# A change to a kernel

A Trainium2 kernel in raw Bass. Each change is traced through the code before it is run; then its result is given, and at the end why.

## The inputs

From the reference program:

~~~python
D_MODEL = 1024
BATCH = 1
SEQ = 512
DEPTH = 2
RET_HEADS = 4
RET_QK_DIM = 128
RET_V_DIM = 256
RET_QK_W = RET_HEADS * RET_QK_DIM
RET_V_W = RET_HEADS * RET_V_DIM
RET_CHUNK = 128
ROPE_BASE = 10000.0
POOL_WINDOWS = (2, 4, 8, 16)
POOL_GROUPS = 4
POOL_GROUP_DIM = D_MODEL // 8
POOL_W = POOL_GROUPS * POOL_GROUP_DIM
N_BRANCH = 2
IN_W = 2 * RET_QK_W + 2 * RET_V_W + POOL_W + N_BRANCH * D_MODEL
IN_SPLITS = (RET_QK_W, 2 * RET_QK_W, 2 * RET_QK_W + RET_V_W, 2 * RET_QK_W + 2 * RET_V_W,
             2 * RET_QK_W + 2 * RET_V_W + POOL_W, 2 * RET_QK_W + 2 * RET_V_W + POOL_W + D_MODEL)
N_EXPERTS = 16
N_GROUPS = 4
EXPERTS_PER_GROUP = N_EXPERTS // N_GROUPS
TOP_K = 2
D_EXPERT = D_MODEL // 2
MOE_BLOCK = 256
EPS = 1e-6
kernel_name = "hybrid_retention_pool_grouped_moe_adaln"
_drawn_inputs = setup_inputs
def setup_inputs(seed: int = 0) -> dict:
    key = jax.random.key(seed)
    ks = jax.random.split(key, 20)
    f32 = jnp.float32
    nrm = lambda k, shape, sc: jax.random.normal(k, shape, f32) * sc
    return {
        "x": nrm(ks[0], (BATCH, SEQ, D_MODEL), 1.0),
        "c": nrm(ks[1], (BATCH, D_MODEL), 1.0),
        "w_ada": nrm(ks[2], (DEPTH, D_MODEL, 6 * D_MODEL), 0.5 * D_MODEL ** -0.5),
        "b_ada": nrm(ks[3], (DEPTH, 6 * D_MODEL), 0.02),
        "norm1_g": 1.0 + nrm(ks[4], (DEPTH, D_MODEL), 0.02),
        "norm2_g": 1.0 + nrm(ks[5], (DEPTH, D_MODEL), 0.02),
        "w_in": nrm(ks[6], (DEPTH, D_MODEL, IN_W), D_MODEL ** -0.5),
        "w_ret_o": nrm(ks[7], (DEPTH, RET_V_W, D_MODEL), RET_V_W ** -0.5),
        "pool_w": nrm(ks[8], (DEPTH, POOL_GROUPS, POOL_GROUP_DIM, POOL_GROUP_DIM), POOL_GROUP_DIM ** -0.5),
        "pool_scale": 1.0 + nrm(ks[9], (DEPTH, POOL_W), 0.1),
        "w_pool_o": nrm(ks[10], (DEPTH, POOL_W, D_MODEL), POOL_W ** -0.5),
        "w_out": nrm(ks[11], (DEPTH, D_MODEL, D_MODEL), D_MODEL ** -0.5),
        "w_router": nrm(ks[12], (D_MODEL, N_EXPERTS), D_MODEL ** -0.5),
        "b_router": nrm(ks[13], (N_EXPERTS,), 0.01),
        "w_e_gate": nrm(ks[14], (DEPTH, N_EXPERTS, D_MODEL, D_EXPERT), D_MODEL ** -0.5),
        "w_e_up": nrm(ks[15], (DEPTH, N_EXPERTS, D_MODEL, D_EXPERT), D_MODEL ** -0.5),
        "w_e_down": nrm(ks[16], (DEPTH, N_EXPERTS, D_EXPERT, D_MODEL), D_EXPERT ** -0.5),
        "final_g": 1.0 + nrm(ks[17], (D_MODEL,), 0.02),
    }
def setup_inputs(seed=0):
    import zlib
    import numpy as np
    out = dict(_drawn_inputs(seed))
    spreads = {}
    factors = {}
    for name, (base, spread) in spreads.items():
        noise = np.random.default_rng([zlib.crc32(name.encode()), seed]).standard_normal(out[name].shape)
        drawn = base * np.exp(spread * noise) if base else spread * noise
        out[name] = __import__('jax').numpy.asarray(drawn.astype(out[name].dtype))
    for name, factor in factors.items():
        out[name] = (out[name] * factor).astype(out[name].dtype)
    return out
~~~

## The kernel

This version passes the check below. Parts that the changes do not touch are left out, as marked.

~~~python
from contextlib import ExitStack
import numpy as np
import concourse.bass as bass
from concourse import mybir
F32 = mybir.dt.float32
F32R = mybir.dt.float32r
I32 = mybir.dt.int32
ALU = mybir.AluOpType
ACT = mybir.ActivationFunctionType
AX = mybir.AxisListType.X
P = 128
D = 1024
T = 512
DEPTH = 2
NT = T // P
# ... lines 16 to 19 left out
NE = 16
NG = 4
EPS = 1e-6
CAP = 128
LEVELS = T // CAP
XG_SLOTS = 4
NOV = 2 * T // CAP - 1
GROUPS = [("q", 4), ("k", 4), ("v0", 4), ("v1", 4), ("u", 4), ("g0", 4), ("g1", 4), ("ap0", 4), ("ar0", 4),
# ... lines 28 to 33 left out
MIX = sum(n for _, n in GROUPS)
EXP = 12
PROD = MIX + EXP * NE
NADA = 12
ADA_PIECES = 4
RAW_SLOTS = 8
W_SLOTS = 4
PRE = 4 * ADA_PIECES
RAW_MIX = MIX + NADA * ADA_PIECES
# ... lines 43 to 91 left out
def constants():
# ... lines 93 to 101 left out
    put("iota", np.tile(i, (P, 1)))
    diag, diag0, off = np.zeros((P, 4, P)), np.zeros((P, 4, 16)), np.zeros((P, 4, 16))
    for g, w in enumerate(WINDOWS):
        a = np.zeros((2 * P, 2 * P))
        for s in range(2 * P):
            lo = max(s + 1 - w, 0)
# ... lines 108 to 130 left out
def build(nc, w, x_in, c_in, consts, rotary, ada_rows, pool_w, pool_scale, final_g, out):
    mod = nc.dram_tensor("mod_rows", (DEPTH * NADA, 512), F32, kind="Internal").ap()
    x_state = nc.dram_tensor("x_state", (P, NT * D), F32, kind="Internal").ap()
    h_rows = nc.dram_tensor("h_rows", (2 * T, D), F32, kind="Internal").ap()
    y_rows = nc.dram_tensor("y_rows", (2 * T, D), F32, kind="Internal").ap()
    h_tiles = h_rows.rearrange("(j t p) d -> t p j d", j=2, t=NT)
    y_tiles = y_rows.rearrange("(j t p) d -> t p j d", j=2, t=NT)
    with ExitStack() as ctx:
        def sem(name):
            return ctx.enter_context(nc.semaphore(name))
# ... lines 141 to 145 left out
        def sb(name, shape, dtype, offset):
            return nc.alloc_sbuf_tensor_at(name, shape, dtype, offset=offset)
# ... lines 148 to 154 left out
        A = region(32)
        q_rot = sb("q_rot", [P, NT, 512], F32, A)
        k_rot = sb("k_rot", [P, NT, 512], F32, A + 8192)
        qT = sb("qT", [P, HEADS, T], F32, A + 16384)
        kT = sb("kT", [P, HEADS, T], F32, A + 24576)
        yT_hi = sb("yT_hi", [P, 8, T], F32R, A)
        yT_lo = sb("yT_lo", [P, 8, T], F32R, A + 16384)
        xgT_hi = sb("xgT_hi", [P, 2, D], F32R, A + 8192)
        xgT_lo = sb("xgT_lo", [P, 2, D], F32R, A + 16384)
        hid = sb("hid", [P, 512], F32, A + 24576)
        hidT_hi = sb("hidT_hi", [P, 512], F32R, A + 26624)
        hidT_lo = sb("hidT_lo", [P, 512], F32R, A + 28672)
        y_pair = sb("y_pair", [P, NT, 2, D], F32, A)
        cond_wide = sb("cond_wide", [P, 8, P], F32, A)
        first_rows = sb("first_rows", [1, 4, 2, 512], F32, A + 4096)
        o_hot = sb("o_hot", [P, 8, P], F32, A)
        o_x = sb("o_x", [P, D], F32, A + 4096)
        o_xT = sb("o_xT", [P, 8, P], F32, A + 8192)
        o_w = sb("o_w", [P, 1024], F32, A + 12288)
        o_sig = sb("o_sig", [P, 2, 256], F32, A + 16384)
        o_hid = sb("o_hid", [P, 512], F32, A + 18432)
        o_hidT = sb("o_hidT", [P, 4, P], F32, A + 20480)
        hot = sb("hot", [P, 2, NT, P], F32R, A + 24576)
        B = region(16)
        y = sb("y", [P, NT, D], F32, B)
        ypT_hi = sb("ypT_hi", [P, 4, T], F32R, B)
        ypT_lo = sb("ypT_lo", [P, 4, T], F32R, B + 8192)
        y_out = sb("y_out", [P, 2, D], F32, B)
        squares = sb("squares", [P, D], F32, B)
        o_y = sb("o_y", [P, D], F32, B + 8192)
        C = region(16)
        x = sb("x", [P, NT, D], F32, C)
# ... lines 187 to 189 left out
        merged = sb("merged", [P, 2, NT, 512], F32, C)
        Dr = region(11)
        scores = sb("scores", [P, 2, T], F32, Dr)
        kv_sum = sb("kv_sum", [P, 3, DV], F32, Dr + 4096)
# ... lines 194 to 199 stand in the diff
        scale_row = sb("scale_row", [P, D], F32, region(4))
        gate_row = sb("gate_row", [P, D], F32, region(4))
        ada_acc = sb("ada_acc", [P, 2, 512], F32, region(4))
        ada_add = sb("ada_add", [P, 2, P], F32, region(1))
# ... lines 204 to 209 left out
        def small(name, n, dtype=F32):
            return sb(name, [P, n], dtype, region(((n * 4 + 63) // 64) * 64 / 1024))
        router_at = B + 8192
        def router_small(name, n, dtype=F32):
            nonlocal router_at
            router_at += (n * 4 + 63) // 64 * 64
            return sb(name, [P, n], dtype, router_at - (n * 4 + 63) // 64 * 64)
        pscale = small("pscale", 4)
        cond = small("cond", 8)
        cond_raw = small("cond_raw", 8)
        ones_r = small("ones_r", P, F32R)
        y_ss = small("y_ss", 16)
        y_std = small("y_std", 16)
        y_rs = small("y_rs", 16)
        x_ss = small("x_ss", 4)
        x_ss0 = small("x_ss0", 4)
        x_ms0 = small("x_ms0", 4)
        x_std = small("x_std", 4)
        x_rs = small("x_rs", 4)
        lg = router_small("lg", 64)
        probs = router_small("probs", 64)
        s4 = router_small("s4", 16)
        s4b = router_small("s4b", 16)
        rt = router_small("rt", 128)
        pairs = router_small("pairs", 96)
        lg_parts = router_small("lg_parts", T)
        r1 = router_small("r1", 4)
        top = router_small("top", 8)
# ... lines 238 to 244 stand in the diff
        slotf = small("slotf", 8)
        posk = router_small("posk", 8)
        hotid = router_small("hotid", 128, F32R)
        ovt = router_small("ovt", 16 * NOV)
        ovt2 = router_small("ovt2", 16 * NOV)
# ... lines 250 to 256 stand in the diff
        o_idx = small("o_idx", 1, I32)
        o_idx_any = small("o_idx_any", 1, I32)
        assert at <= 229344 and router_at <= B + 16384
        def k(name):
            o, n = CONST_AT[name]
            return const[:, o:o + n]
        ps = ctx.enter_context(nc.psum_tensor("ps", [P, 8, 512], F32))
# ... lines 264 to 286 left out
        h_ready = sem("h_ready")
# ... lines 288 to 314 left out
        row_stored = [sem(f"row_stored{i}") for i in range(2)]
        h_half = sem("h_half")
        logits_ready = sem("logits_ready")
        parts_ready = sem("parts_ready")
        parts_copied = sem("parts_copied")
        max_off = sem("max_off")
# ... lines 321 to 326 stand in the diff
        gathered = [sem(f"gathered{i}") for i in range(XG_SLOTS)]
        xgT_ready = sem("xgT_ready")
        xgT_hi_ready = sem("xgT_hi_ready")
        xgT_lo_ready = sem("xgT_lo_ready")
# ... lines 331 to 336 left out
        slots_ready = sem("slots_ready")
# ... lines 338 to 357 left out
        def apart(eng):
            eng.sem_inc(steps, 1)
        @block.sync
        def _(sp):
            def load(piece, s, used):
                sp.wait_ge(raw_used, used)
                if piece in UNUSED:
                    sp.sem_inc(landed[s], 16)
                    return
                sp.dma_start(raw[:, s], w[bass.ds(piece, 1)].rearrange("o p n -> (o p) n")).then_inc(landed[s], 16)
# ... lines 368 to 377 left out
            for t in range(NT):
                sp.dma_start(x[:, t], x_in[:, t * D:(t + 1) * D]).then_inc(x_landed[t], 16)
            for piece in range(PRE, PRE + RAW_SLOTS):
                first_load(piece)
            for l in range(DEPTH):
# ... lines 383 to 387 left out
                for i in (1, 0):
                    if i:
                        sp.wait_ge(w_used, w_done(l, MIX - 1))
# ... lines 391 to 413 left out
        def _(act):
            act.sem_inc(state_ready, 3)
            act.dma_start(cond_raw[:], c_in).then_inc(c_landed, 16)
            act.dma_start(first_rows[:].rearrange("p a b n -> p (a b n)"),
                          ada_rows[0:4].rearrange("a n -> (a n)").unsqueeze(0)).then_inc(first_rows_landed, 16)
# ... lines 419 to 428 left out
            def row_deviations(t):
                act.activation(squares[:], x[:, t], ACT.Square, accum_out=x_ss[:, t:t + 1])
                act.drain()
                act.activation(x_std[:, t:t + 1], x_ss[:, t:t + 1], ACT.Sqrt, bias=k("eps"),
                               scale=1.0 / D).then_inc(x_std_ready, 1)
# ... lines 434 to 438 left out
            def second_half_deviation(t):
                act.activation(squares[:, 512:1024], x[:, t, 512:1024], ACT.Square, accum_out=x_ss[:, t:t + 1])
                act.drain()
                act.activation(x_std[:, t:t + 1], x_ss[:, t:t + 1], ACT.Sqrt, bias=x_ms0[:, t:t + 1],
                               scale=1.0 / D).then_inc(x_std_ready, 1)
            def second_norm_copy(l, t):
                for j in range(2):
                    n = 2 * t + j
                    act.wait_ge(unit_ready, unit_value(l, "h2", n))
# ... lines 448 to 530 left out
            def during(l, name, j):
                if name == "q":
                    copy_rows(l, "q", j)
                elif name in ("v0", "v1"):
                    which, dst = ("q", qT) if name == "v0" else ("k", kT)
                    act.wait_ge(unit_ready, unit_value(l, which, j))
# ... lines 537 to 549 left out
            def expert(l, e):
# ... lines 551 to 554 left out
                def hi_e(n):
# ... lines 556 to 558 left out
                    else:
                        turn = (PRE + RAW_MIX + r) // RAW_SLOTS + (1 if r < RAW_SLOTS else 0)
                        act.wait_ge(landed[r % RAW_SLOTS], l * LANDS + 16 * turn)
                    act.wait_ge(w_used, q0 + (MIX + n + 1))
                    act.activation(w_hi[:, n % W_SLOTS], expert_piece(e, n), ACT.Copy).then_inc(w_hi_ready, 1)
                def sig(half):
                    act.wait_ge(w_used, q0 + (MIX + 4 * half + 4 + W_SLOTS))
# ... lines 566 to 588 left out
            def gathered_hi(E, slot):
                for j in range(2):
                    act.wait_ge(xgT_ready, E * 2 + (j + 1 + 2))
# ... lines 592 to 596 left out
            for t in range(NT):
                act.wait_ge(x_landed[t], 16)
                row_deviations(t)
                if t == 0:
                    act.wait_ge(first_sum, 3)
                    act.activation(shift_row[:, 512:1024], ps[:, 1], ACT.Copy).then_inc(first_copied, 1)
# ... lines 603 to 609 left out
            for l in range(DEPTH):
# ... lines 611 to 640 left out
                for e in range(NE):
                    if e == NE - 1:
                        act.wait_ge(slots_ready, l + 1)
# ... lines 644 to 659 left out
                for p in range(2):
                    act.wait_ge(row_stored[p], l * 160 + 160)
# ... lines 662 to 669 left out
        def _(v):
            v.sem_inc(raw_used, 2 * RAW_SLOTS)
            v.sem_inc(y_copied, 1)
            v.sem_inc(acc_free, 4)
            v.sem_inc(unit_free, 2)
            v.sem_inc(kv_used, 2)
            v.sem_inc(y_read, 2)
            v.sem_inc(gated, 2)
# ... lines 678 to 683 left out
            v.tensor_copy(cond_wide[:], cond[:].unsqueeze(2).broadcast_to([P, 8, P])).then_inc(cond_ready, 1)
            def lo(l, q, r):
                v.wait_ge(w_hi_ready, l * PROD + (q + 1))
                v.tensor_tensor(w_lo[:, q % W_SLOTS], raw[:, r % RAW_SLOTS], w_hi[:, q % W_SLOTS],
                                ALU.subtract).then_inc(raw_used, 1)
            def ada_products(j, slot, acc):
                for i in range(2):
                    piece = raw[:, slot, 512 * i:512 * i + 512]
                    c = cond[:, 2 * j + i:2 * j + i + 1]
                    if j == 0 and i == 0:
                        one = v.tensor_scalar(ada_acc[:, acc], piece, c, None, ALU.mult)
                    else:
                        one = v.scalar_tensor_tensor(ada_acc[:, acc], piece, c, ada_acc[:, acc], ALU.mult, ALU.add)
# ... lines 697 to 700 left out
            def ada_finish(a_all, scale):
                v.wait_ge(ada_sum, a_all + 1)
                v.wait_ge(ada_add_landed, (a_all + 1) * 16)
                one = v.tensor_tensor(ada_row[:], ps[:, 7, 0:P], ada_add[:, 0], ALU.add)
                if scale:
                    v.drain()
                    one = v.scalar_tensor_tensor(ada_row[:], ada_row[:], 1.0, ada_add[:, 1], ALU.add, ALU.mult)
# ... lines 708 to 714 left out
            for half in range(2):
# ... lines 716 to 719 left out
                cols = slice(512 * half, 512 * half + 512)
                v.scalar_tensor_tensor(scale_row[:, cols], ps[:, 2 + half], 1.0, scale_row[:, cols], ALU.add, ALU.mult)
# ... lines 722 to 724 left out
            v.sem_inc(x_final, NT)
            def inverse_deviation(before, t):
                v.wait_ge(x_std_ready, before + (t + 1))
                v.reciprocal(x_rs[:, t:t + 1], x_std[:, t:t + 1])
                v.drain()
# ... lines 730 to 752 stand in the diff
            def unit_lo_half(l, name, n, dst_hi, dst_lo, t, j):
                bank = 4 + (UNIT0[name] + n) % 2
                v.wait_ge(unit_hi, l * NSPLIT + (SPLIT0[name] + n + 1))
                where = (slice(None), slice(4 * j, 4 * j + 4), slice(t * P, (t + 1) * P))
# ... lines 757 to 763 left out
            def read_group(l, g):
                name = NAMES[g]
                for t in range(NT):
                    if name in ("g0", "g1"):
# ... lines 768 to 770 left out
                        v.tensor_tensor(tmp[:, t % 2], tmp[:, t % 2], ps[:, t], ALU.mult).then_inc(acc_free, 1)
                        v.drain()
                        for j in range(2):
                            h = 2 * pair + j
                            yh = y[:, t, h * DV:(h + 1) * DV]
                            one = v.scalar_tensor_tensor(yh, yh, y_rs[:, 4 * h + t:4 * h + t + 1],
                                                         tmp[:, t % 2, j * DV:(j + 1) * DV], ALU.mult, ALU.mult)
                        one.then_inc(gated, 1)
                    elif name in ("P0", "P1"):
# ... lines 780 to 782 left out
                        v.tensor_tensor(m, m, ps[:, t], ALU.mult).then_inc(acc_free, 1)
                    elif name in ("R0", "R1"):
# ... lines 785 to 787 left out
                        v.tensor_tensor(sig_ret[:, t], sig_ret[:, t], ps[:, t], ALU.mult).then_inc(acc_free, 1)
                        v.drain()
                        v.tensor_tensor(m, m, sig_ret[:, t], ALU.add).then_inc(merged_add, 1)
            def read_output(l, half, t):
# ... lines 792 to 796 left out
                cols = slice(512 * half, 512 * half + 512)
                v.tensor_tensor(tmp[:, t % 2], ps[:, t], gate_row[:, cols], ALU.mult).then_inc(acc_free, 1)
                v.drain()
                v.tensor_tensor(x[:, t, cols], x[:, t, cols], tmp[:, t % 2], ALU.add).then_inc(x_added, 1)
            def retention_pair(l, h0):
                def mask(h):
                    v.wait_ge(score_ready, l * HEADS + (h + 1))
                    v.tensor_tensor(scores[:, h % 2].rearrange("p (n c) -> p n c", n=NT),
                                    ps[:, 4 + h % 2].rearrange("p (n c) -> p n c", n=NT),
                                    k("causal").unsqueeze(1).broadcast_to([P, NT, P]), ALU.mult).then_inc(score_masked, 1)
                def kv(h):
                    for n in range(3):
# ... lines 809 to 814 left out
                        else:
                            src = ps[:, 6, DV:2 * DV] if n == 1 else ps[:, 0, 0:DV]
                            v.scalar_tensor_tensor(kv_sum[:, n], kv_sum[:, n - 1], GAMMA_C[h], src, ALU.mult,
                                                   ALU.add).then_inc(kv_used, 1)
                        v.drain()
                def y_tiles(h, part, bank):
                    v.wait_ge(y_ready, l * 8 + (2 * h + part + 1))
                    for n in (2 * part, 2 * part + 1):
                        v.tensor_scalar(y[:, n, h * DV:(h + 1) * DV], ps[:, bank, DV * (n % 2):DV * (n % 2) + DV],
                                        k("xi")[:, h:h + 1], None, ALU.mult).then_inc(y_read, 1)
# ... lines 825 to 836 left out
            def rotary(l, name, t):
# ... lines 838 to 850 left out
                v.tensor_tensor(dst, dst, tmp[:, t % 2], ALU.add).then_inc(rot_done, 1)
# ... lines 852 to 854 left out
            def during(l, name, j):
# ... lines 856 to 868 left out
                elif name == "ar0":
                    for n in PW_UNITS[j]:
                        v.wait_ge(unit_hi, l * NSPLIT + (SPLIT0["pw"] + n + 1))
                        v.scalar_tensor_tensor(ypT_lo[:, n], ps[:, 4 + (UNIT0["pw"] + n) % 2], pscale[:, n:n + 1],
                                               ypT_hi[:, n], ALU.mult, ALU.subtract).then_inc(unit_free, 1)
# ... lines 874 to 903 left out
            def both_chosen(dst, at_expert):
                v.tensor_tensor(rt[:].rearrange("p (j n) -> p j n", j=2), hots[:].rearrange("p (j n) -> p j n", j=2),
                                at_expert.unsqueeze(1).broadcast_to([P, 2, NE * NT]), ALU.mult)
                v.drain()
                v.tensor_reduce(dst[:], rt[:].rearrange("p (s e) -> p s e", e=NE), AX, ALU.add)
                v.drain()
            def route_tokens(l):
# ... lines 911 to 913 left out
                rt3 = rt[:, 0:64].rearrange("p (t e) -> p t e", e=NE)
                rt4 = rt[:, 0:64].rearrange("p (s e) -> p s e", e=4)
# ... lines 916 to 918 left out
                hot1 = hots[:, 0:64].rearrange("p (t e) -> p t e", e=NE)
                hot2 = hots[:, 64:128].rearrange("p (t e) -> p t e", e=NE)
                def wide(a, n=NE):
                    return a.unsqueeze(2).broadcast_to([P, NT, n])
                def first_largest(dst3, src3, biggest, n, rev):
                    tt(dst3, src3, wide(biggest, n), ALU.is_equal)
                    tt(dst3, dst3, rev.unsqueeze(1).broadcast_to([P, NT, n]), ALU.mult)
                    v.tensor_reduce(r1[:], dst3, AX, ALU.max)
                    v.drain()
                    tt(dst3, dst3, wide(r1[:], n), ALU.is_equal)
                v.wait_ge(logits_ready, l + 1)
                tt(lg3, ps[:, 6, 0:64].rearrange("p (t e) -> p t e", e=NE),
                   k("br").unsqueeze(1).broadcast_to([P, NT, NE]), ALU.add)
# ... lines 932 to 935 left out
                v.tensor_tensor(pairs3[:, :, 0:3], pr4[:, :, 0:3], pr4[:, :, 1:4], ALU.add)
                v.tensor_tensor(pairs3[:, :, 3:5], pr4[:, :, 0:2], pr4[:, :, 2:4], ALU.add)
                tt(pairs3[:, :, 5:6], pr4[:, :, 0:1], pr4[:, :, 3:4], ALU.add)
# ... lines 939 to 943 left out
                group = s4b[:].unsqueeze(2).broadcast_to([P, NT * NG, 4])
                tt(rt4, pr4, group, ALU.mult)
# ... lines 946 to 948 left out
                v.scalar_tensor_tensor(rt3, hot1, -4.0, rt3, ALU.mult, ALU.add)
# ... lines 950 to 953 left out
                v.tensor_tensor(chosen[:], hots[:, 0:64], hots[:, 64:128], ALU.add).then_inc(chosen_ready, 1)
                v.tensor_tensor(r1[:], top[:, 0:4], top[:, 4:8], ALU.add)
                v.drain()
                v.reciprocal(r1[:], r1[:])
                v.drain()
                v.tensor_tensor(wts[:, 0:4], top[:, 0:4], r1[:], ALU.mult)
# ... lines 960 to 984 stand in the diff
                v.tensor_copy(ovc[:, 16:32], ovn[:])
                v.drain()
                a, b = ovc, ovd
                for s in (1, 2, 4, 8):
                    tt(b[:, 16:32], a[:, 16:32], a[:, 16 - s:32 - s], ALU.add)
                    a, b = b, a
                tt(ov_range_f[:, 0:1], ov_range_f[:, 0:1], ov_range_f[:, 1:2], ALU.add)
                tt(ovd[:, 16:32], ovc[:, 16:32], ovn[:], ALU.subtract)
# ... lines 993 to 997 left out
                block_id = k("blockid").unsqueeze(2).broadcast_to([P, NOV, NE])
                v.tensor_tensor(t3, ovd[:, 16:32].unsqueeze(1).broadcast_to([P, NOV, NE]), block_id, ALU.is_le)
                tt(t23, ovc[:, 16:32].unsqueeze(1).broadcast_to([P, NOV, NE]), block_id, ALU.is_gt)
                tt(t3, t3, t23, ALU.mult)
                tt(t3, t3, k("eid").unsqueeze(1).broadcast_to([P, NOV, NE]), ALU.mult)
# ... lines 1003 to 1023 stand in the diff
                    cols = slice(512 * j, 512 * j + 512)
                    v.tensor_tensor(xgT_lo[:, slot, cols], ps[:, 4 + j], xgT_hi[:, slot, cols],
                                    ALU.subtract).then_inc(xgT_lo_ready, 1)
            def expert(l, e):
# ... lines 1028 to 1031 left out
                def lo_e(n):
                    v.wait_ge(w_hi_ready, q0 + (MIX + n + 1))
                    v.tensor_tensor(w_lo[:, n % W_SLOTS], expert_piece(e, n), w_hi[:, n % W_SLOTS],
                                    ALU.subtract).then_inc(raw_used, 1)
                def hidden(half):
                    v.wait_ge(act_sig, E * 2 + (half + 1))
                    v.tensor_tensor(hid[:, 256 * half:256 * half + 256], tmp[:, half, 0:256], ps[:, half, 256:512],
                                    ALU.mult).then_inc(hid_ready, 1)
                def hidT(half):
                    v.wait_ge(hidT_hi_ready, E * 2 + (half + 1))
                    cols = slice(256 * half, 256 * half + 256)
                    v.tensor_tensor(hidT_lo[:, cols], ps[:, 6 + half, 0:256], hidT_hi[:, cols],
                                    ALU.subtract).then_inc(hidT_lo_ready, 1)
                def rows_out(before, half):
                    if half == 0:
                        v.wait_ge(w_used, l * PROD + (MIX + EXP * before + EXP + W_SLOTS))
                        v.wait_ge(row_stored[before % 2], l * 160 + (before // 2) * 16 + 32)
                    cols = slice(512 * half, 512 * half + 512)
                    one = v.tensor_tensor(y_out[:, before % 2, cols], ps[:, 2 + half], gate_row[:, cols], ALU.mult)
# ... lines 1051 to 1068 left out
                if not last:
                    lo_e(12)
                    gathered_lo(E + 1, 1 - odd, [0])
                    lo_e(13)
                    gathered_lo(E + 1, 1 - odd, [1])
                    lo_e(14)
                    lo_e(15)
# ... lines 1076 to 1081 stand in the diff
                    v.scalar_tensor_tensor(x[:, t], y_pair[:, t, 0], wts[:, t:t + 1], x[:, t], ALU.mult, ALU.add)
                    v.drain()
                if 1 in parts:
                    v.scalar_tensor_tensor(x[:, t], y_pair[:, t, 1], wts[:, 4 + t:5 + t], x[:, t], ALU.mult,
                                           ALU.add).then_inc(x_final, 1)
            def normed_output(t):
# ... lines 1088 to 1090 left out
                v.scalar_tensor_tensor(x[:, t], x[:, t], x_rs[:, t:t + 1], scale_row[:], ALU.mult,
                                       ALU.mult).then_inc(norm_done, 1)
            for l in range(DEPTH):
                if l == 0:
                    norm_tile(0, 0, "h1", 0)
                    lo(0, 0, RAW_OF_W[0])
                    norm_lo(0, "h1", 0)
                    for q in range(1, W_SLOTS):
                        lo(0, q, RAW_OF_W[q])
# ... lines 1100 to 1115 left out
                for q in range(LAST["O0"] + 1):
# ... lines 1117 to 1123 left out
                                read_output(l, 0, t)
                        misc(l, NAMES[g])
                    lo(l, q + W_SLOTS, RAW_OF_W[q + W_SLOTS])
                for t in range(NT):
# ... lines 1128 to 1135 stand in the diff
                        before, count = overflow_blocks(v, l)
                    expert(l, e)
                with v.If(count > 0):
                    v.wait_ge(w_used, l * PROD + (PROD + W_SLOTS))
                    apart(v)
                    with v.Fori(0, count) as slot:
                        b = slot + before
                        for j in range(2):
                            for t in range(NT):
                                one = v.tensor_scalar(o_hot[:, 4 * j + t], k("iota"), ov_base[:, 0:1],
                                                      slotf[:, 4 * j + t:4 * j + t + 1], ALU.add, ALU.is_equal)
                        v.drain()
                        v.tensor_scalar(ov_base[:], ov_base[:], float(CAP), None, ALU.add).then_inc(ov_step, 1)
                        v.wait_ge(ov_step, b * OV_STEPS + 2)
                        v.tensor_scalar(o_idx_any[:], ps[:, 6, 0:1], -1.0, 0.0, ALU.add, ALU.max)
                        v.tensor_scalar(o_idx[:], ps[:, 6, 0:1], -1.0, None, ALU.add).then_inc(ov_step, 1)
# ... lines 1152 to 1155 left out
                        for half in range(2):
                            v.tensor_tensor(o_sig[:, half], o_sig[:, half], ps[:, half, 0:256], ALU.mult)
                        v.drain()
                        for half in range(2):
                            one = v.tensor_tensor(o_hid[:, 256 * half:256 * half + 256], o_sig[:, half],
                                                  ps[:, half, 256:512], ALU.mult)
# ... lines 1162 to 1165 left out
                        v.tensor_tensor(o_y[:, 0:512], ps[:, 2], gate_row[:, 0:512], ALU.mult)
                        v.tensor_tensor(o_y[:, 512:1024], ps[:, 3], gate_row[:, 512:1024], ALU.mult).then_inc(ov_step, 1)
                        v.drain()
                v.nop()
                if l < DEPTH - 1:
                    for q in range(W_SLOTS):
                        lo(l + 1, q, RAW_OF_W[q])
# ... lines 1173 to 1179 left out
        def _(pe):
            pe.sem_inc(w_used, W_SLOTS)
            pe.sem_inc(xgT_ready, 2)
# ... lines 1183 to 1186 left out
            def product(l, g, j, t):
# ... lines 1188 to 1195 left out
                for i in range(2):
                    cols = slice(t * P, (t + 1) * P)
# ... lines 1198 to 1210 left out
            def group(l, g):
# ... lines 1212 to 1214 left out
                for j in range(n):
                    for t in range(NT):
# ... lines 1217 to 1224 left out
                        if name in ("v0", "v1") and t == 2:
                            which, src = ("q", q_rot) if name == "v0" else ("k", k_rot)
                            pe.wait_ge(rot_done, l * 8 + (4 * (which == "k") + j + 1))
                            transposes(l, which, j, src[:, j])
# ... lines 1229 to 1238 left out
            def group_tile(l, g, t):
                for j in range(GROUPS[g][1]):
                    if g == 0 and t < NT - 1 and j == 2:
                        norm_transposes(l, 0, "h1", t + 1)
                    if g == NGROUP - 1 and t >= 2 and j == 2:
                        norm_transposes(l, 1, "h2", t - 2)
# ... lines 1245 to 1251 left out
            def transposes(l, name, n, src):
                bank = unit(l, name, n)
                for i in range(4):
                    one = pe.transpose(bank[:, i * P:(i + 1) * P], src[:, i * P:(i + 1) * P], ident)
                one.then_inc(unit_ready, 1)
            def norm_transposes(l, which, name, t):
                if which == 0 or t < NT - 1:
                    pe.wait_ge(h_ready, l * 8 + (4 * which + t + 1))
                for j in range(2):
                    if which == 1 and t == NT - 1:
                        if j == 0:
# ... lines 1263 to 1269 stand in the diff
            def router_parts(l, t0, t1):
                at_wr = CONST_AT["wr"][0]
                for i in range(8):
                    if i % 4 == 0:
                        pe.wait_ge(unit_free, unit_value(l, "h2", 2 * (t1 - 1) + i // 4) + 2)
# ... lines 1275 to 1280 left out
            def retention_pair(l, h0):
                def score(h):
                    for n in range(NT):
                        cols = slice(n * P, (n + 1) * P)
                        one = pe.matmul(ps[:, 4 + h % 2, cols], kT[:, h, cols], qT[:, h, cols], start=True, stop=True)
# ... lines 1286 to 1325 left out
            def misc(l, name):
                if name == "u":
# ... lines 1328 to 1330 left out
                    for g in range(4):
# ... lines 1332 to 1337 left out
                                          skip_group_check=True)
                            a, b = 16 if t == 0 else 0, P if t == NT - 1 else P + 16
                            one = pe.matmul(bank[:, t * P + a:t * P + b], src, band[:, a:b], start=False, stop=t == NT - 1,
                                            skip_group_check=True)
# ... lines 1342 to 1349 stand in the diff
                        one = pe.transpose(ps[:, 4 + j, i * P:(i + 1) * P], xg[e % XG_SLOTS][:, c:c + P], ident)
                    one.then_inc(xgT_ready, 1)
            def expert(l, e):
                E = l * NE + e
# ... lines 1354 to 1357 left out
                def halves_ready(n):
                    pe.wait_ge(raw_used, r0 + (PRE + RAW_MIX + n + 1 + RAW_SLOTS))
# ... lines 1360 to 1385 left out
                def hidden_transposes(half):
                    pe.wait_ge(hid_ready, E * 2 + (half + 1))
                    for i in range(2):
                        c = 256 * half + i * P
                        one = pe.transpose(ps[:, 6 + half, i * P:(i + 1) * P], hid[:, c:c + P], ident)
# ... lines 1391 to 1396 stand in the diff
                down(8)
                down(9)
                if not last:
                    gathered_transposes(l, e + 1)
# ... lines 1401 to 1427 left out
            for l in range(DEPTH):
# ... lines 1429 to 1439 left out
                norm_transposes(l, 1, "h2", 2)
                pe.wait_ge(acc_free, acc_value(l, NGROUP - 1, 0))
                keep_busy(3)
                router_parts(l, 0, 3)
                keep_busy(2)
                norm_transposes(l, 1, "h2", 3)
# ... lines 1446 to 1451 left out
                keep_busy(29)
                pe.wait_ge(chosen_ready, l + 1)
                pe.matmul(ps[:, 7, 0:NE * NT], before_r[:], chosen[:], start=True, stop=False)
                for s in range(1, NT):
                    pe.matmul(ps[:, 7, NE * s:NE * NT], ones_r[:], chosen[:, 0:NE * (NT - s)], start=False, stop=s == NT - 1)
# ... lines 1457 to 1473 stand in the diff
                        before, count = overflow_blocks(pe, l)
                    expert(l, e)
                with pe.If(count > 0):
                    pe.wait_ge(y_copied, l * NE + (NE + 1))
# ... lines 1478 to 1508 left out
        def _(pool):
            pool.dma_start(const[:], consts).then_inc(consts_landed, 16)
            def add_load(a_all):
                src = ada_rows[bass.ds(4 + a_all, 1)].rearrange("o (a i n) -> (o i) a n", a=2, i=4)
                pool.dma_start(ada_add[0:P:32], src).then_inc(ada_add_landed, 16)
            def mod_store(a_all, parity):
                pool.wait_ge(ada_row_ready, a_all + 1)
                apart(pool)
                pool.dma_start(mod[bass.ds(a_all, 1)].rearrange("o (i n) -> (o i) n", i=4), ada_row[0:P:32]
                               ).then_inc(mod_stored[parity], 16)
            def broadcast_rows(dst, first, semaphore):
# ... lines 1520 to 1527 stand in the diff
                if e + XG_SLOTS < NE:
                    pool.wait_ge(xgT_ready, E * 2 + 4)
                    gather(l, e + XG_SLOTS)
                pool.wait_ge(y_copied, E + 2)
                pool.indirect_dma_start(y_rows, bass.IndirectOffsetOnAxis(ap=idx[:, e:e + 1], axis=0), y_out[:, e % 2], None,
                                        bounds_check=2 * T - 1, oob_is_err=False).then_inc(row_stored[e % 2], 16)
            pool.wait_ge(ada_add_clear, 1)
            for l in range(DEPTH):
# ... lines 1536 to 1538 left out
                pool.dma_start(pw[:].rearrange("p g d -> p (g d)"), pool_w[bass.ds(l, 1)].rearrange("o p n -> (o p) n")).then_inc(pw_landed, 16)
                pool.dma_start(pscale[:], pool_scale[bass.ds(l, 1)].rearrange("o p n -> (o p) n")).then_inc(pw_landed, 16)
                pool.wait_ge(h_ready, l * 8 + 4)
# ... lines 1542 to 1544 left out
                for a in range(columns(l)):
# ... lines 1546 to 1556 left out
                    if a == 5:
# ... lines 1558 to 1560 left out
                        broadcast_rows(shift_row, l * NADA + 2, norm_rows)
                        broadcast_rows(scale_row, l * NADA + 4, norm_rows)
                for half in range(2):
                    pool.wait_ge(merged_ready, l * 8 + (4 * half + 4))
                    apart(pool)
                    pool.dma_start(x[:, 2 * half:2 * half + 2].rearrange("p t d -> p (t d)"),
                                   x_state[:, half * 2 * D:(half + 1) * 2 * D]).then_inc(x_back[half], 16)
# ... lines 1568 to 1574 stand in the diff
                apart(pool)
                broadcast_rows(gate_row, l * NADA + 6, gate_landed)
                if l < DEPTH - 1:
                    broadcast_rows(shift_row, l * NADA + 8, norm_rows)
                    broadcast_rows(scale_row, l * NADA + 10, norm_rows)
# ... lines 1580 to 1587 stand in the diff
                        pool.wait_ge(slots_ready, l + 1)
                        before, count = overflow_blocks(pool, l)
                    expert(l, e)
                with pool.If(count > 0):
                    for p in range(2):
                        pool.wait_ge(row_stored[p], l * 160 + 160)
                    apart(pool)
                    with pool.Fori(0, count) as slot:
                        b = slot + before
                        e = pool.value_load(ov_expert[0:1, bass.ds(slot, 1)], min_val=0, max_val=NE - 1)
                        pool.wait_ge(ov_step, b * OV_STEPS + 3)
                        apart(pool)
                        pool.indirect_dma_start(o_x[:], None, h_rows, bass.IndirectOffsetOnAxis(ap=o_idx_any[:, 0:1], axis=0)
                                                ).then_inc(ov_x, 16)
                        for n in range(EXP):
                            pool.wait_ge(ov_step, b * OV_STEPS + (5 + n if n < 8 else 17 + n - 8))
                            apart(pool)
                            pool.dma_start(o_w[:], w[bass.ds(l * RAW + e * EXP + (PRE + RAW_MIX + n), 1)].rearrange("o p n -> (o p) n")
# ... lines 1606 to 1608 left out
                        pool.indirect_dma_start(y_rows, bass.IndirectOffsetOnAxis(ap=o_idx[:, 0:1], axis=0), o_y[:], None,
# ... lines 1610 to 1614 left out
            pool.dma_start(scale_row[:], final_g.broadcast_to([P, D])).then_inc(norm_rows, 16)
            for p in range(2):
                pool.wait_ge(mod_stored[p], 16 * STORES[p])
def weight_stream(w_ada, w_in, w_ret_o, w_pool_o, w_out, w_gate, w_up, w_down):
    out = np.empty((PIECES, P, 1024), np.float32)
    def rows(m, j, c):
        return m[256 * j:256 * j + 256, 512 * c:512 * c + 512].reshape(2, P, 512).transpose(1, 0, 2).reshape(P, 1024)
    n = 0
    for c in range(4):
        for j in range(ADA_PIECES):
            out[n] = rows(w_ada[0], j, c)
            n += 1
    group_of = [g for g, m in GROUPS for _ in range(m)]
    for l in range(DEPTH):
        for s in STREAM:
            if s[0] == "ada":
                a, j = s[1:]
                layer, c = (l, 4 + a) if a < 8 else (min(l + 1, DEPTH - 1), a - 8)
                out[n] = rows(w_ada[layer], j, c)
# ... lines 1634 to 1640 left out
        for e in range(NE):
            for half in range(2):
                cols = slice(256 * half, 256 * half + 256)
# ... lines 1644 to 1693 left out
~~~

## The check

Each version is built for the chip and then run in the instruction-level simulator with its race detector on. The run must end, and the outputs must be finite and agree with the reference within bounds. A version can fail by a data race, a semaphore race, a deadlock, NaN or inf, wrong values, a read of memory that it has not written, or a refusal by the build. The simulator fills memory that was never written with NaN and refuses most reads of bytes that still belong to an earlier tile.

## Change 1, to the kernel above

~~~diff
--- before.py
+++ after.py
@@ -194,6 +194,8 @@
         state = sb("state", [P, 3, DV], F32, Dr + 7168)
         y_sq = sb("y_sq", [P, DV], F32, Dr + 10240)
         h_nat = sb("h_nat", [P, 2, D], F32, Dr)
+        h2 = [sb(f"h2_{t}", [P, D], F32, o) for t, o in enumerate((Dr, Dr + 4096, A, A + 4096))]
+        hot0 = sb("hot0", [P, NT, P], F32, A + 28672)
         sig_ret = sb("sig_ret", [P, NT, 512], F32, Dr)
         xg = [sb(f"xg{s}", [P, D], F32, at_s) for s, at_s in enumerate((A, A + 4096, Dr, Dr + 4096))]
         shift_row = sb("shift_row", [P, D], F32, region(4))
@@ -238,7 +240,8 @@
         wts = small("wts", 8)
         hots = router_small("hots", 128)
         chosen = router_small("chosen", 64, F32R)
-        pos = router_small("pos", 64)
+        chosen_f = router_small("chosen_f", 64)
+        pos = router_small("pos", 80)
         ovn = router_small("ovn", 16)
         ovc = router_small("ovc", 32)
         ovd = router_small("ovd", 32)
@@ -250,7 +253,6 @@
         ov_range_f = small("ov_range_f", 2)
         ov_base = small("ov_base", 1)
         idx = small("idx", NE, I32)
-        idx_any = small("idx_any", XG_SLOTS, I32)
         spare = small("spare", 1)
         ov_range = small("ov_range", 2, I32)
         ov_expert = small("ov_expert", NOV, I32)
@@ -321,6 +323,7 @@
         exp_done = sem("exp_done")
         chosen_ready = sem("chosen_ready")
         pos_ready = sem("pos_ready")
+        hot0_ready = sem("hot0_ready")
         hot_ready = sem("hot_ready")
         idx_sum = sem("idx_sum")
         idx_ready = sem("idx_ready")
@@ -730,23 +733,21 @@
             def norm_tile(l, which, name, t):
                 if t == 0 and (l or which):
                     v.wait_ge(norm_rows, l * 64 + 32 * which)
-                if t >= 2:
+                if t >= 2 and which == 0:
                     v.wait_ge(unit_ready, unit_value(l, name, 2 * (t - 2) + 1))
-                    if which == 1:
-                        v.wait_ge(row_stored[t % 2], l * 160 + 16)
+                h = h2[t] if which else h_nat[:, t % 2]
                 inverse_deviation(l * 8 + 4 * which, t)
                 if which == 1 and t == NT - 1:
                     for half in range(2):
                         cols = slice(512 * half, 512 * half + 512)
-                        v.scalar_tensor_tensor(h_nat[:, t % 2, cols], x[:, t, cols], x_rs[:, t:t + 1], scale_row[:, cols],
+                        v.scalar_tensor_tensor(h[:, cols], x[:, t, cols], x_rs[:, t:t + 1], scale_row[:, cols],
                                                ALU.mult, ALU.mult)
                         v.drain()
-                        v.tensor_tensor(h_nat[:, t % 2, cols], h_nat[:, t % 2, cols], shift_row[:, cols],
-                                        ALU.add).then_inc(h_ready if half else h_half, 1)
+                        v.tensor_tensor(h[:, cols], h[:, cols], shift_row[:, cols], ALU.add).then_inc(h_ready if half else h_half, 1)
                     return
-                v.scalar_tensor_tensor(h_nat[:, t % 2], x[:, t], x_rs[:, t:t + 1], scale_row[:], ALU.mult, ALU.mult)
-                v.drain()
-                v.tensor_tensor(h_nat[:, t % 2], h_nat[:, t % 2], shift_row[:], ALU.add).then_inc(h_ready, 1)
+                v.scalar_tensor_tensor(h[:, 0:D], x[:, t], x_rs[:, t:t + 1], scale_row[:], ALU.mult, ALU.mult)
+                v.drain()
+                v.tensor_tensor(h[:, 0:D], h[:, 0:D], shift_row[:], ALU.add).then_inc(h_ready, 1)
             def norm_lo(l, name, t):
                 for j in range(2):
                     unit_lo_half(l, name, 2 * t + j, hT_hi, hT_lo, t, j)
@@ -960,25 +961,32 @@
                 v.tensor_tensor(wts[:, 4:8], top[:, 4:8], r1[:], ALU.mult)
                 v.tensor_tensor(hotid[:].rearrange("p (s e) -> p s e", e=NE), hots[:].rearrange("p (s e) -> p s e", e=NE),
                                 k("slotid").unsqueeze(2).broadcast_to([P, 2 * NT, NE]), ALU.mult)
-                lo(l, MIX, RAW_MIX)
+                v.tensor_tensor(chosen_f[:], hots[:, 0:64], hots[:, 64:128], ALU.add)
                 v.wait_ge(pos_ready, l + 1)
-                v.tensor_copy(pos[:], ps[:, 7, 0:64])
-                v.drain()
-                both_chosen(posk, pos[:])
+                v.tensor_copy(pos[:], ps[:, 7, 0:80])
+                v.drain()
+                for t in range(NT):
+                    one = v.tensor_scalar(hot0[:, t], k("iota"), pos[:, NE * t:NE * t + 1], chosen_f[:, NE * t:NE * t + 1],
+                                          ALU.is_equal, ALU.mult)
+                one.then_inc(hot0_ready, 1)
+                both_chosen(posk, pos[:, 0:64])
                 for j in range(2):
                     for t in range(NT):
                         one = v.tensor_scalar(hot[:, j, t], k("iota"), posk[:, 4 * j + t:4 * j + t + 1], None, ALU.is_equal)
                 one.then_inc(hot_ready, 1)
+                lo(l, MIX, RAW_MIX)
+                gathered_lo(l * NE, 0, [0])
                 lo(l, MIX + 1, RAW_MIX + 1)
-                v.wait_ge(idx_sum, l + 1)
-                v.tensor_scalar(idx_any[:], ps[:, 6, 64:64 + XG_SLOTS], -1.0, 0.0, ALU.add, ALU.max)
-                v.tensor_scalar(idx[:], ps[:, 6, 64:80], -1.0, None, ALU.add).then_inc(idx_ready, 1)
+                gathered_lo(l * NE, 0, [1])
                 for q in range(2, W_SLOTS):
                     lo(l, MIX + q, RAW_MIX + q)
-                v.tensor_scalar(ovn[:], ps[:, 7, 64:80], float(CAP), None, ALU.is_gt)
+                v.wait_ge(idx_sum, l + 1)
+                v.tensor_scalar(idx[:], ps[:, 6, 496:512], -1.0, None, ALU.add).then_inc(idx_ready, 1)
+            def overflow_tables(l):
+                v.tensor_scalar(ovn[:], pos[:, 64:80], float(CAP), None, ALU.is_gt)
                 v.drain()
                 for level in range(2, LEVELS):
-                    v.scalar_tensor_tensor(ovn[:], ps[:, 7, 64:80], float(level * CAP), ovn[:], ALU.is_gt, ALU.add)
+                    v.scalar_tensor_tensor(ovn[:], pos[:, 64:80], float(level * CAP), ovn[:], ALU.is_gt, ALU.add)
                     v.drain()
                 v.memset(ovc[:, 0:16], 0.0)
                 v.memset(ovd[:, 0:16], 0.0)
@@ -1003,21 +1011,19 @@
                 v.tensor_reduce(ovt2[:, 0:NOV], t3, AX, ALU.add)
                 v.drain()
                 v.tensor_copy(ov_expert[:], ovt2[:, 0:NOV])
-            def overflow_slots(l):
                 rt3 = rt[:, 0:64].rearrange("p (t e) -> p t e", e=NE)
-                pos3 = pos[:].rearrange("p (t e) -> p t e", e=NE)
+                pos3 = pos[:, 0:64].rearrange("p (t e) -> p t e", e=NE)
                 v.tensor_scalar(ovd[:, 16:32], ovd[:, 16:32], float(NE - 1), float(CAP), ALU.add, ALU.mult)
                 v.drain()
                 tt(ovd[:, 16:32], ovd[:, 16:32], k("ecap"), ALU.subtract)
-                v.tensor_scalar(rt[:, 0:64], pos[:], float(CAP), None, ALU.is_ge)
+                v.tensor_scalar(rt[:, 0:64], pos[:, 0:64], float(CAP), None, ALU.is_ge)
                 v.drain()
                 tt(rt3, rt3, ovd[:, 16:32].unsqueeze(1).broadcast_to([P, NT, NE]), ALU.mult)
                 tt(rt3, rt3, k("ecap").unsqueeze(1).broadcast_to([P, NT, NE]), ALU.add)
                 tt(pos3, rt3, pos3, ALU.add)
-                both_chosen(slotf, pos[:])
+                both_chosen(slotf, pos[:, 0:64])
                 v.memset(ov_base[:], float(NE * CAP))
-                v.drain()
-                v.sem_inc(slots_ready, 1)
+                v.drain().then_inc(slots_ready, 1)
             def gathered_lo(E, slot, halves=(0, 1)):
                 for j in halves:
                     v.wait_ge(xgT_hi_ready, E * 2 + (j + 1))
@@ -1076,6 +1082,8 @@
                 if last:
                     rows_out(e, 0)
                     rows_out(e, 1)
+                if e == 2:
+                    overflow_tables(l)
             def combine(l, t, parts=(0, 1)):
                 if 0 in parts:
                     v.wait_ge(pair_in[t], l * 16 + 16)
@@ -1128,8 +1136,6 @@
                     read_output(l, 1, t)
                     norm_tile(l, 1, "h2", t)
                 route_tokens(l)
-                gathered_lo(l * NE, 0)
-                overflow_slots(l)
                 v.wait_ge(gate_landed, l * 32 + 32)
                 for e in range(NE):
                     if e == NE - 1:
@@ -1263,7 +1269,8 @@
                             pe.wait_ge(h_half, l + 1)
                         else:
                             pe.wait_ge(h_ready, l * 8 + (4 + t + 1))
-                    transposes(l, name, 2 * t + j, h_nat[:, t % 2, 512 * j:512 * j + 512])
+                    h = h2[t] if which else h_nat[:, t % 2]
+                    transposes(l, name, 2 * t + j, h[:, 512 * j:512 * j + 512])
             def keep_busy(n):
                 for _ in range(n):
                     pe.matmul(ps[:, 0], ones_r[:], ones_r[:].unsqueeze(1).broadcast_to([P, 4, P]), start=True, stop=True)
@@ -1342,8 +1349,25 @@
                         one.then_inc(unit_ready, 1)
                     units_done(l, "mix")
                     retention_pair(l, 2)
+            def first_rows_selected(l):
+                pe.wait_ge(hot0_ready, l + 1)
+                for j in range(2):
+                    for i in range(4):
+                        c = (4 * j + i) * P
+                        for t in range(NT):
+                            one = pe.matmul(ps[:, 4 + j, i * P:(i + 1) * P], h2[t][:, c:c + P], hot0[:, t], start=t == 0,
+                                            stop=t == NT - 1)
+                    one.then_inc(xgT_ready, 1)
+            def row_ids(l):
+                pe.wait_ge(hot_ready, l + 1)
+                for j in range(2):
+                    for t in range(NT):
+                        one = pe.matmul(ps[:, 6, 496:512], hot[:, j, t], hotid[:, 64 * j + NE * t:64 * j + NE * t + NE],
+                                        start=j == 0 and t == 0, stop=j == 1 and t == NT - 1)
+                one.then_inc(idx_sum, 1)
             def gathered_transposes(l, e):
-                pe.wait_ge(gathered[e % XG_SLOTS], 16 * ((l * NE + e) // XG_SLOTS + 1))
+                turn = l * 3 + e // XG_SLOTS if e % XG_SLOTS == 0 else (l * NE + e) // XG_SLOTS + 1
+                pe.wait_ge(gathered[e % XG_SLOTS], 16 * turn)
                 for j in range(2):
                     for i in range(4):
                         c = (4 * j + i) * P
@@ -1391,6 +1415,8 @@
                     one.then_inc(hidT_ready, 1)
                 for n in range(6):
                     gate_up(n)
+                    if e == 0 and n == 1:
+                        row_ids(l)
                 hidden_transposes(0)
                 gate_up(6)
                 gate_up(7)
@@ -1457,17 +1483,10 @@
                 for s in range(NT):
                     one = pe.matmul(ps[:, 7, 64:80], ones_r[:], chosen[:, NE * s:NE * s + NE], start=s == 0, stop=s == NT - 1)
                 one.then_inc(pos_ready, 1)
-                keep_busy(10)
-                pe.wait_ge(hot_ready, l + 1)
-                for j in range(2):
-                    for t in range(NT):
-                        one = pe.matmul(ps[:, 6, 64:80], hot[:, j, t], hotid[:, 64 * j + NE * t:64 * j + NE * t + NE],
-                                        start=j == 0 and t == 0, stop=j == 1 and t == NT - 1)
-                one.then_inc(idx_sum, 1)
-                keep_busy(28)
+                keep_busy(9)
                 pe.wait_ge(acc_free, acc_value(l, NGROUP - 1, NT - 1))
-                gathered_transposes(l, 0)
-                keep_busy(8)
+                first_rows_selected(l)
+                keep_busy(2)
                 for e in range(NE):
                     if e == NE - 1:
                         pe.wait_ge(slots_ready, l + 1)
@@ -1520,8 +1539,7 @@
                 src = mod[bass.ds(first, 2)].rearrange("a n -> (a n)").unsqueeze(0).broadcast_to([P, D])
                 pool.dma_start(dst[:], src).then_inc(semaphore, 16)
             def gather(l, e):
-                rows = idx_any[:, e:e + 1] if e < XG_SLOTS else idx[:, e:e + 1]
-                pool.indirect_dma_start(xg[e % XG_SLOTS][:], None, h_rows, bass.IndirectOffsetOnAxis(ap=rows, axis=0),
+                pool.indirect_dma_start(xg[e % XG_SLOTS][:], None, h_rows, bass.IndirectOffsetOnAxis(ap=idx[:, e:e + 1], axis=0),
                                         bounds_check=2 * T - 1, oob_is_err=False).then_inc(gathered[e % XG_SLOTS], 16)
             def expert(l, e):
                 E = l * NE + e
@@ -1568,7 +1586,7 @@
                 for t in range(NT):
                     pool.wait_ge(h_ready, l * 8 + (4 + t + 1))
                     apart(pool)
-                    pool.dma_start(h_tiles[t], h_nat[:, t % 2].unsqueeze(1).broadcast_to([P, 2, D])).then_inc(row_stored[t % 2], 16)
+                    pool.dma_start(h_tiles[t], h2[t][:].unsqueeze(1).broadcast_to([P, 2, D])).then_inc(row_stored[t % 2], 16)
                 pool.wait_ge(x_added, l * 8 + 8)
                 for p in range(2):
                     pool.wait_ge(mod_stored[p], l * 96 + 8 * columns(l))
@@ -1580,8 +1598,9 @@
                 for p in range(2):
                     pool.wait_ge(row_stored[p], l * 160 + 32)
                 pool.wait_ge(idx_ready, l + 1)
+                pool.wait_ge(xgT_ready, l * NE * 2 + 4)
                 apart(pool)
-                for e in range(XG_SLOTS):
+                for e in range(1, XG_SLOTS):
                     gather(l, e)
                 for e in range(NE):
                     if e == NE - 1:
~~~

### Trace

1. Hunks in order.
- New `h2` tiles at Dr, Dr+4096, A, A+4096 (4096 B per partition each). New `hot0` [P,4,128] F32 at A+28672.
- `chosen_f` is added, `pos` grows to 80, `idx_any` is dropped, `hot0_ready` is new.
- `norm_tile` writes `h2[t]` for which == 1. Its `unit_ready` and `row_stored` waits now go only with, or vanish from, the old two-slot buffer.
- `route_tokens`: `pos` copies bank 7 columns 0:80, `hot0` is built, `lo` and `gathered_lo` interleave, and `idx` comes from bank 6 columns 496:512.
- The overflow code becomes `overflow_tables`, called after expert 2. `slots_ready` rides on a drain.
- PE: `first_rows_selected` fills banks 4 and 5, `row_ids` runs inside expert 0, and the `gathered` turns change.
- Pool: unclamped `idx` everywhere, stores from `h2[t]`, a wait on `xgT_ready`, and first gathers for e = 1..3.

2. Removed waits in `norm_tile`. The old t=2 write hit the slot of t=0, so it needed the transposes and store of tile 0. Now four disjoint 4096 B ranges exist. Reuse against tile 0 is gone, and Dr and Dr+4096 are the old `h_nat` halves, so t=0,1 touch what they touched before. The h1 path keeps its wait.

3. What still lives at A..A+8192 when t=2,3 are normed? `yT_hi` covers A..A+16384, 2048 B per block. Norm tile 2 is written while O1's tile 3 product may run. If O1 read its left operand from `yT_hi`, that would be a race. The lines of `product` and `GROUPS` are left out. The printed code gives partial evidence: `sig_ret` holds one half, so R0 and R1 read yT separately, and R1 needs yT late. The residual normed transposes go to `hT`, for tile t-2 during tile t, which fits an operand held in hT whose column block has been consumed. Nothing printed puts the merged transpose in A. This stays an open risk, not a fault.

4. `hot0` bytes: A+28672..30720. `hot` ends at A+24576+4096 = A+28672, adjacent. It shares bytes with `hidT_lo`, which expert 0 writes only after `hidT_hi_ready`, which follows PE's hidden transposes, after PE read `hot0`. At its write, Vector has passed `pos_ready`, behind all of PE's earlier reads of yT_lo or of layer 0's hidT_lo. Ordered.

5. `hot` and `hid` share A+24576, and `row_ids` has moved later. Can `hidden(0)` overwrite `hot` first? It waits on `act_sig`, and `sig(0)` waits `w_used` for MIX+4 pieces. PE issues `row_ids` after `gate_up(1)`, ahead of pieces 2 and 3, and matmuls complete in order. Vector also waits on `idx_sum` before any expert code. Closed twice.

6. Cycle check. Vector: hot0_ready, hot_ready, lo(MIX), gathered_lo half 0, lo(MIX+1), half 1, lo of MIX+2 and MIX+3, then `idx_sum`. PE: pos_ready, keep_busy(9), `first_rows_selected` on hot0_ready, then expert 0 pieces 0 and 1, then `row_ids`. Pieces 0 and 1 need low halves and xgT_lo, all issued before Vector's wait. ScalarE's order of the first high halves and `gathered_hi` is left out, but neither needs `idx_sum`. Pool needs `idx_ready` for its gathers; PE needs the first of them at `gathered_transposes(l, 1)` after `down(9)`. No cycle.

7. Semaphore numbers. `xgT_ready` starts at 2; two increments give 4 at l=0, matching Pool's `l * NE * 2 + 4` and `gathered_hi`'s 3 and 4. Layer 1: 2+32+2 = 36 = 32+4. Slot 0 now has three gathers a layer: e=4,8,12 give turns 1,2,3, then 4,5,6. Slots 1..3: e=1 gives 1, e=13 gives 4, layer 1 e=1 gives (17)//4+1 = 5. Right. `row_stored` counts are unchanged: two stores per parity, 32.

8. Do gathers overwrite `h2` while it is read? xg1 is h2[3], xg2 is h2[0], xg3 is h2[1], and xg0 is h2[2]. Pool waits both `row_stored` at 32 and `xgT_ready` at 4, after all of PE's `h2` reads. The transposes into h2 units precede these in PE order. e=4 into xg0 follows as well. Ordered.

9. Unclamped `idx`. An empty slot gives -1, and with `oob_is_err=False` the row is skipped, as for every e >= 4 before. The first use of each xg formerly filled all 128 rows. Now skipped rows hold `h2_3`, `h2_0`, `h2_1`, and for e=4 `h2_2`. Every partition and column of those was written, finite, in the same layer. Are they refused as another tile's? These are fixed-address views in raw code, already aliased, and the bytes are written; a name-based refusal cannot be shown from the lines. The garbage rows reach y_rows only through the same -1 index, hence are dropped.

10. Values for expert 0. out[feature, slot] = sum over tokens of h2[t] × hot0[t]. `hot0` is (iota == pos of expert 0) × chosen, so each slot gets one token; pos ≥ 128 matches none, and empty slots get zeros. Both operands are F32 like `kT`/`qT`. The two pointer scalars share F32. Columns land as [feature, slot], the same orientation as the transposes.

11. PSUM. Banks 4,5: each 128-column group finishes before the next start flag clears the bank's bits, so no open group is lost. Earlier readers of the banks are covered by `router_parts`' `unit_free` wait. PE then waits for the last `acc_free`. Bank 6: `row_ids` stands before `hidden_transposes(0)`, which needs `hid_ready`; Vector reads `idx` before that in its strict FIFO. Bank 7 is read once, before `hidden_transposes(1)`; the later overflow code reads `pos` in SBUF.

12. `overflow_tables` after expert 2. It reads `hots`, `pos`, `rt`, all from B+8192 up; `y_out` ends at B+8192, and `o_y` comes only in the overflow loop. `slots_ready` is needed at e = 15 only, so Vector never stalls others in a ring. The increment on a drain is the completion form that the Trainium skill's PSUM page recommends. Whether `t3` is defined in the moved lines is not printed; lines 993 to 997 sit where it would be.

13. Router space. Printed items: 640+512+384+2048+128+512+256+256+320+64+128+128+64+512+448+448 = 6848 B, against 8192. Growth is 320 B, and `idx_any` frees space in the other area. It fits unless the omitted lines are large, and those beside them use `small`.

14. Weighing. No fault is established on the printed lines. The riskiest access is the write of `h2[2]` and `h2[3]` into A during O1, whose clearance depends on an unseen operand. Next come the stale rows of xg, finite by the full `h2` writes at the same addresses. The gather reuse is closed by `pool.wait_ge(xgT_ready, l * NE * 2 + 4)`. The forecast is a pass.

Verdict before the run: it passes the check (chance of passing: 75 in 100).

### Result

The version passed the check.

## Why change 1 passed

A near version read memory that it had not written, or went out of bounds:

~~~text
RuntimeError: Attempt to read data for sbuf tensor chosen_f_138 (id: 95) accessed memory that's potentially conflicting with
  - chosen_137 (line 147, 
~~~

From that version to this one:

~~~diff
--- before.py
+++ after.py
@@ -241,5 +241,5 @@
         hots = router_small("hots", 128)
         chosen = router_small("chosen", 64, F32R)
-        chosen_f = sb("chosen_f", [P, 64], F32, router_at - 256)
+        chosen_f = router_small("chosen_f", 64)
         pos = router_small("pos", 80)
         ovn = router_small("ovn", 16)
@@ -962,4 +962,5 @@
                 v.tensor_tensor(hotid[:].rearrange("p (s e) -> p s e", e=NE), hots[:].rearrange("p (s e) -> p s e", e=NE),
                                 k("slotid").unsqueeze(2).broadcast_to([P, 2 * NT, NE]), ALU.mult)
+                v.tensor_tensor(chosen_f[:], hots[:, 0:64], hots[:, 64:128], ALU.add)
                 v.wait_ge(pos_ready, l + 1)
                 v.tensor_copy(pos[:], ps[:, 7, 0:80])
~~~

`first_rows_selected` fills expert 0's operand from `h2[t]` and `hot0`, so `hot0` must be right. Its mask scalar is `chosen_f[:, NE * t:NE * t + 1]`. In this version `chosen_f = router_small("chosen_f", 64)` has 256 bytes of its own, and `v.tensor_tensor(chosen_f[:], hots[:, 0:64], hots[:, 64:128], ALU.add)` fills them under that name. The `pos` copy and `v.drain()` stand between that write and the read.

The near version placed it with `sb("chosen_f", [P, 64], F32, router_at - 256)`. `chosen` is 64 four-byte elements and was allocated just before, so both names covered the same 256 bytes, and only `chosen` was written. The message names that pair: a read of `chosen_f_138` met bytes belonging to `chosen_137`. The deciding rule comes from the message and the stated check: most reads are refused while the bytes still belong to another tensor, even where they hold the wanted numbers. What that alias would give on a chip was not run.

Elsewhere, `pool.wait_ge(xgT_ready, l * NE * 2 + 4)` holds the gathers off `h2` until the selection has read it: 4 in layer 0, 36 in layer 1. `row_ids` ends before `idx_sum`, which Vector awaits before any `hid` write over `hot`.

The trace in hindsight. The forecast was right. Steps 5 to 8 carried it: 4 and 36 for `xgT_ready`, turns 1, 2, 3 then 4, 5, 6 for slot 0, and 32 for `row_stored` all recount, as do the 6848 bytes of step 13. But `chosen_f` got only a mention in step 1, its size in step 13 and, under the name chosen, a product in step 10; its writer was never named, and a missing writer under that name is the near version's fault. Step 9 left name-based refusal open; the message proves it exists, while the pass shows that the simulator accepted the `xg` reads. Why it did is not printed. Steps 3 and 12 rested on left-out lines (`product`, `t3`); the pass settles both, step 3 for the simulator only.

To carry over. When a change adds a second name for a value at a hand-computed offset, check that the bytes are written under the name that is read, since the checker can refuse the alias even when the numbers there are right.
